# A change to a kernel

A Trainium2 kernel in raw Bass. Each change is traced through the code before it is run; then its result is given, and at the end why.

## The inputs

From the reference program:

~~~python
D_MODEL = 2048
BATCH = 1
SEQ = 256
DEPTH = 1
N_MEM = 256
MEM_HEADS = 4
MEM_HD = 256
BRANCH_WIDTH = 1024
MEM_WIDTH = MEM_HEADS * MEM_HD
HG_HEADS = 8
HG_DK = 128
HG_DV = 128
HG_WIDTH = HG_HEADS * HG_DK
HG_CHUNK = 64
MLA_HEADS = 8
MLA_Q_RANK = 512
MLA_KV_RANK = 512
MLA_NOPE = 128
MLA_ROPE = 64
MLA_V = 128
MLA_QK = MLA_NOPE + MLA_ROPE
MLA_WIDTH = MLA_HEADS * MLA_V
ROPE_THETA = 10000.0
Q_BLOCK = 128
N_BRANCH = 3
D_FF = -(-8 * D_MODEL // (3 * 256)) * 256
ALPHA = (2.0 * DEPTH) ** 0.25
BETA = (8.0 * DEPTH) ** -0.25
LN_EPS = 1e-5
RMS_EPS = 1e-6
IN_SPLITS = (HG_WIDTH, HG_WIDTH, HG_WIDTH, HG_WIDTH, HG_WIDTH,
             MLA_Q_RANK, MLA_KV_RANK, MLA_ROPE, MEM_WIDTH, N_BRANCH * D_MODEL)
IN_WIDTH = sum(IN_SPLITS)
kernel_name = "hybrid_hgrn2_mla_memory_deepnorm_encoder"
_drawn_inputs = setup_inputs
def setup_inputs(seed: int = 0) -> dict:
    key = jax.random.key(seed)
    ks = jax.random.split(key, 24)
    f32 = jnp.float32
    L = DEPTH
    def nrm(k, shape, scale):
        return jax.random.normal(k, shape, f32) * scale
    def gain(k, shape):
        return 1.0 + 0.02 * jax.random.normal(k, shape, f32)
    return {
        "x": nrm(ks[0], (BATCH, SEQ, D_MODEL), 1.0),
        "mem": nrm(ks[1], (BATCH, N_MEM, D_MODEL), 1.0),
        "positions": jnp.tile(jnp.arange(SEQ, dtype=jnp.int32)[None, :], (BATCH, 1)),
        "ln_emb_g": gain(ks[2], (D_MODEL,)),
        "ln_emb_b": nrm(ks[3], (D_MODEL,), 0.02),
        "hgrn_lb_logits": nrm(ks[4], (2, DEPTH + 1, HG_WIDTH), 0.5),
        "w_in": nrm(ks[5], (L, D_MODEL, IN_WIDTH), D_MODEL ** -0.5),
        "hgrn_norm_g": gain(ks[6], (L, HG_DV)),
        "mla_g_cq": gain(ks[7], (L, MLA_Q_RANK)),
        "mla_g_ckv": gain(ks[8], (L, MLA_KV_RANK)),
        "mla_w_uq": nrm(ks[9], (L, MLA_Q_RANK, MLA_HEADS * MLA_QK), MLA_Q_RANK ** -0.5),
        "mla_w_ukv": nrm(ks[10], (L, MLA_KV_RANK, MLA_HEADS * (MLA_NOPE + MLA_V)), MLA_KV_RANK ** -0.5),
        "mem_w_kv": nrm(ks[11], (L, D_MODEL, 2 * MEM_WIDTH), D_MODEL ** -0.5),
        "w_branch": nrm(ks[12], (L, N_BRANCH, BRANCH_WIDTH, D_MODEL), BETA * BRANCH_WIDTH ** -0.5),
        "w_o": nrm(ks[13], (L, D_MODEL, D_MODEL), BETA * D_MODEL ** -0.5),
        "ln1_g": gain(ks[14], (L, D_MODEL)),
        "ln1_b": nrm(ks[15], (L, D_MODEL), 0.02),
        "w_ffn_gate": nrm(ks[16], (L, D_MODEL, D_FF), D_MODEL ** -0.5),
        "w_ffn_up": nrm(ks[17], (L, D_MODEL, D_FF), D_MODEL ** -0.5),
        "w_ffn_down": nrm(ks[18], (L, D_FF, D_MODEL), BETA * D_FF ** -0.5),
        "ln2_g": gain(ks[19], (L, D_MODEL)),
        "ln2_b": nrm(ks[20], (L, D_MODEL), 0.02),
    }
def setup_inputs(seed=0):
    import zlib
    import numpy as np
    out = dict(_drawn_inputs(seed))
    spreads = {}
    factors = {'mem': 3.369,
     'ln_emb_b': 2.709,
     'hgrn_lb_logits': 8.0,
     'hgrn_norm_g': 177.424,
     'mla_g_cq': 8.0,
     'mla_g_ckv': 8.0,
     'mla_w_uq': 3.732,
     'mla_w_ukv': 3.011,
     'mem_w_kv': 3.171,
     'ln1_g': 2.673,
     'ln2_g': 24.731,
     'ln2_b': 24.382,
     'ln1_b': 6.073}
    for name, (base, spread) in spreads.items():
        noise = np.random.default_rng([zlib.crc32(name.encode()), seed]).standard_normal(out[name].shape)
        drawn = base * np.exp(spread * noise) if base else spread * noise
        out[name] = __import__('jax').numpy.asarray(drawn.astype(out[name].dtype))
    for name, factor in factors.items():
        out[name] = (out[name] * factor).astype(out[name].dtype)
    return out
~~~

## The kernel

This version passes the check below. Parts that the changes do not touch are left out, as marked.

~~~python
from contextlib import ExitStack
import numpy as np
import concourse.bass as bass
from concourse import mybir
F32 = mybir.dt.float32
F32R = mybir.dt.float32r
I32 = mybir.dt.int32
ALU = mybir.AluOpType
ACT = mybir.ActivationFunctionType
P = 128
D = 2048
T = 256
TT = T // P
KD = D // P
# ... lines 15 to 19 left out
NOPE, ROPE, VD = 128, 64, 128
HALF = ROPE // 2
MEM_HEADS, MEM_HD = 4, 256
DFF = 5632
KF = DFF // P
PIECE = 2048
FF_COLUMNS = DFF // 512
SQ = 32
QUADS = P // SQ
# ... lines 29 to 37 left out
PHASES = [("mem_k", 8), ("mem_v", 8), ("c_q", 4), ("c_kv", 4), ("f_fw", 8), ("f_bw", 8), ("q_hg", 8), ("i_hg", 8),
          ("uq_nope", 2), ("uq_rope", 1), ("uk", 2), ("uv", 2), ("k_rope", 1), ("q_mem", 8), ("g_hg", 8),
          ("gates", 48), ("branch", 24), ("w_o", 16), ("ffn", 88), ("down", 44)]
FIRST = {}
PIECES = 0
for _name, _count in PHASES:
# ... lines 44 to 50 stand in the diff
for _name, _count in PHASES:
    GROUP[_name] = _g
    _g += GROUPS[_name]
TWO_BY_256 = ("c_q", "c_kv", "gates", "branch", "ffn")
SPLIT = ("mem_k", "f_fw", "f_bw", "q_hg", "q_mem", "g_hg")
LOW = {}
for _name in SPLIT:
    for _k in range(GROUPS[_name]):
# ... lines 59 to 65 stand in the diff
EARLY_PARTS = [(n, HALF_PIECE * h) for n in range(EARLY) for h in range(2)]
MEM_PARTS = [slice(4 * c, 4 * c + 4) for c in range(4)]
# ... lines 68 to 70 left out
STATS_SLOT, NORM_SLOT = 6, 8
CONST_SLOT = 16
FOUR_BLOCKS = [FIRST["uq_nope"], FIRST["uq_nope"] + 1, FIRST["uq_rope"], FIRST["uk"], FIRST["uk"] + 1]
# ... lines 74 to 79 left out
class Nth:
    def __init__(self, c, i=None, step=0):
        self.c, self.i, self.step = c, i, step
    def __add__(self, k):
        return Nth(self.c + k, self.i, self.step)
    def at(self, m):
        assert self.step % m == 0
        return self.c % m
    def over(self, m):
        assert self.step % m == 0
        return self.c // m if self.i is None else self.i * (self.step // m) + self.c // m
    def value(self):
        return self.over(1)
def hg_count(pair, step):
    return 11 * pair + (step if step < 10 else 10)
def encoder_program(nc, stream, mem_t, x, pos, ln_rows, lb_logits, hg_gain, c_gains, inv_freq, identity, level_masks,
                    head_mask, out):
    scratch = nc.dram_tensor("scratch", (UNITS, P, 512), F32, kind="Internal").ap()
    h_scratch = nc.dram_tensor("h_scratch", (T, D), F32, kind="Internal").ap()
    turned_scratch = nc.dram_tensor("turned_scratch", (2, TT * QUADS, P, P), F32, kind="Internal").ap()
    merged_scratch = nc.dram_tensor("merged_scratch", (4, TT * QUADS, P, P), F32, kind="Internal").ap()
# ... lines 101 to 103 left out
    def at(name, kb, shape, dt=F32):
        return nc.alloc_sbuf_tensor_at(name, [P] + shape, dt, offset=base + int(kb * KB))
    raw = at("raw", 0, [4, PIECE])
    weight_lo = at("weight_lo", 0, [4, PIECE], F32R)
    weight_hi = at("weight_hi", 32, [4, PIECE], F32R)
    act_both = at("act_both", 64, [KD, 2, T], F32R)
    act_hi, act_lo = act_both[:, :, 0, :], act_both[:, :, 1, :]
# ... lines 111 to 147 left out
    k_rope = at("k_rope", 180, [2, T])
# ... lines 149 to 171 left out
    product = at("product", 128, [TT, 512])
    merged_blocks = at("merged_blocks", 136, [TT * QUADS, P])
# ... lines 174 to 185 stand in the diff
    lb = small[:, 32:48].rearrange("p (d h) -> p d h", d=2)
    lb_rest = small[:, 48:64].rearrange("p (d h) -> p d h", d=2)
# ... lines 188 to 200 left out
    with ExitStack() as ctx:
        pair = [ctx.enter_context(nc.psum_tensor(f"pair{i}", [P, 2, 512], F32)) for i in range(2)]
        side = [ctx.enter_context(nc.psum_tensor(f"side{i}", [P, 512], F32)) for i in range(4)]
        def sem(name):
            return ctx.enter_context(nc.semaphore(name))
# ... lines 206 to 211 left out
        piece_used = sem("piece_used")
        pair_free = [sem(f"pair_free{i}") for i in range(2)]
# ... lines 214 to 229 left out
        h_done = sem("h_done")
# ... lines 231 to 233 left out
        turned_l = sem("turned_l")
# ... lines 235 to 284 left out
        m_in = sem("m_in")
# ... lines 286 to 292 stand in the diff
        z_in = [sem(f"z_in{i}") for i in range(4)]
        rows1_in = sem("rows1_in")
        rows2_in = sem("rows2_in")
        ff_h = sem("ff_h")
        ff_l = sem("ff_l")
# ... lines 298 to 309 left out
        def raw_of(n):
            return (extra_raw if extra(n) else raw)[:, n.at(4), :]
# ... lines 312 to 315 left out
        def landed(n):
            if extra(n):
                return extra_in[n.at(4)], 16
            return raw_full[n.at(4)], (Nth(n.c // 4, n.i, n.step // 4).value() + (0 if past_extra(n) else 1) - (1 if n.at(4) < EARLY else 0)) * 16
        def past_extra(n):
# ... lines 321 to 326 stand in the diff
            g = g if isinstance(g, Nth) else Nth(g)
            eng.wait_ge(pair_free[g.at(2)], g.over(2) + 1)
# ... lines 329 to 332 left out
        def _(sp):
            def phase(name, pattern, **sizes):
                return stream[FIRST[name]:FIRST[name] + dict(PHASES)[name]].rearrange(pattern, **sizes)
# ... lines 336 to 367 left out
            def loads(a, b):
                rounds = (b - a) // 4
                if rounds > 1 and (b <= FIRST["c_q"] or FIRST["f_fw"] <= a and b <= FIRST["gates"]):
                    with sp.Fori(0, rounds) as i:
                        for j in range(4):
                            load(Nth(a + j, i, 4))
                    a += 4 * rounds
                for n in range(a, b):
                    load(Nth(n))
# ... lines 377 to 487 left out
            for j in (14, 10):
                load(Nth(first + j))
            fetch_z(3)
            for j in (15, 11):
                load(Nth(first + j))
# ... lines 493 to 524 stand in the diff
                    sp.wait_ge(out_rows, 4 * t + j + 1)
                    sp.dma_start(out[t * P:(t + 1) * P, part], z[:, t, part]).then_inc(out_done, 16)
            sp.wait_ge(out_done, 16 * 4 * TT)
        @block.gpsimd
        def _(pool):
            pool.memset(ones[:], 1.0).then_inc(ones_set, 1)
            def hg_pack_k(p, s):
                k = hg_count(p, s)
                dst = k_hat[:, k % 2]
# ... lines 534 to 537 left out
                if s == 11:
                    pool.wait_ge(hg_taken, hg_count(p, 9) + 1)
                    o = q_hg[:, 2 * p:2 * p + 2, :]
                    pool.tensor_tensor(dst, o, o, ALU.mult).then_inc(hg_packed_k, 1)
# ... lines 542 to 545 left out
                if s == 0:
                    pool.tensor_tensor(dst, pre_c[:], pre_d[:], ALU.add).then_inc(hg_packed_k, 1)
# ... lines 548 to 559 left out
        def _(act):
            steps = [0]
            def chain(ins):
                steps[0] += 1
                ins.then_inc(act_step, 1)
                act.wait_ge(act_step, steps[0])
            def split_hi(n):
                act.wait_ge(*landed(n))
                act.activation(hi_of(n), raw_of(n), ACT.Copy).then_inc(extra_h if extra(n) else h_ready, 1)
            def ended(n):
                act.wait_ge(piece_used, n.value() if isinstance(n, Nth) else n)
# ... lines 571 to 617 left out
            def load_table(func):
                act.activation(spare, hgain, func)
# ... lines 620 to 803 left out
            load_table(ACT.Silu)
# ... lines 805 to 829 stand in the diff
        @block.vector
        def _(dve):
            steps = [0]
            def chain(ins):
                steps[0] += 1
                ins.then_inc(dve_step, 1)
                dve.wait_ge(dve_step, steps[0])
            def split_lo(n):
                if extra(n):
                    dve.wait_ge(extra_h, n.c - FIRST["w_o"] - 11)
                else:
                    dve.wait_ge(h_ready, nth_split(n))
                dve.tensor_tensor(lo_of(n), raw_of(n), hi_of(n).bitcast(F32), ALU.subtract)\
                   .then_inc(extra_l if extra(n) else l_ready, 1)
# ... lines 844 to 878 left out
            def squares(blocks, t, rows, done):
                dst = blocks.rearrange("p (m t) (b k) -> p t k m b", t=TT, k=4)[:, t]
                ins = dve.transpose(dst, rows.rearrange("p (k m b) -> p k m b", k=4, m=QUADS))
                if t == TT - 1:
                    ins.then_inc(done, 1)
# ... lines 884 to 1201 left out
            dve.wait_ge(piece_used, n + 16)
# ... lines 1203 to 1208 left out
            norm_part(1, 2, z, ln1_rows, h_done)
            lo_of_turned(5, 8)
            norm_part(1, 3, z, ln1_rows, h_done)
# ... lines 1212 to 1250 stand in the diff
                zc = z[:, 1, c * 512:(c + 1) * 512]
                dve.tensor_tensor(zc, zc, ln2_rows[:, 0, c * 512:(c + 1) * 512], ALU.mult).then_inc(z_gained, 1)
            dve.wait_ge(tile_summed, 2)
            last_residual(g0 + 3, 4)
# ... lines 1255 to 1261 stand in the diff
            chain(dve.scalar_tensor_tensor(out=v, in0=v, scalar=mv[:, 1, 0:1], in1=ln2_rows[:, 0, 3 * 512:4 * 512],
                                           op0=ALU.subtract, op1=ALU.mult))
            invert_root(5)
            for c in LAST_ORDER[1]:
# ... lines 1266 to 1268 left out
                dve.scalar_tensor_tensor(out=z[:, 1, part], in0=side[c][:] if c < 3 else v, scalar=rstd[:, 1:2],
                                         in1=ln2_rows[:, 1, part], op0=ALU.mult, op1=ALU.add).then_inc(out_rows, 1)
        @block.tensor
        def _(pe):
            def begin(n):
                if extra(n):
                    pe.wait_ge(extra_l, n.c - FIRST["w_o"] - 11)
                else:
                    pe.wait_ge(l_ready, nth_split(n))
            def begin_group(g):
                g = g if isinstance(g, Nth) else Nth(g)
                if g.c >= 2:
                    wait_taken(pe, g + -2)
            def early_piece(n):
# ... lines 1283 to 1298 left out
                mm.then_inc(piece_used, 1)
            def features(n, bank, width, column, kts, k0, both, first, last):
# ... lines 1301 to 1304 left out
                for k in range(kts):
# ... lines 1306 to 1310 left out
                    if not opens:
                        mm = pe.matmul(halves, w_hi[:, k, f], both[:, a, :, :], start=False, stop=closes)
                return mm
            def features_by_three(n, out, width, column, kts, k0, hi, lo, first, last):
                w_hi = hi_of(n).rearrange("p (k c) -> p k c", c=width)
                w_lo = lo_of(n).rearrange("p (k c) -> p k c", c=width)
                for k in range(kts):
                    f = slice(column, column + P)
                    a = k0 + k
                    pe.matmul(out, w_hi[:, k, f], hi[:, a, :], start=first and k == 0, stop=False)
                    pe.matmul(out, w_hi[:, k, f], lo[:, a, :], start=False, stop=False)
# ... lines 1322 to 1328 stand in the diff
                begin(n)
                for t in tiles:
                    out = pair[g % 2][:, t, :].rearrange("p (h c) -> p h c", h=2)
                    for k in range(4):
                        tok = slice(t * P, (t + 1) * P)
                        pe.matmul(out, hi[:, k0 + k, tok], w_hi[:, k, :], start=first and k == 0, stop=False)
                        pe.matmul(out, hi[:, k0 + k, tok], w_lo[:, k, :], start=False, stop=False)
                        mm = pe.matmul(out, lo[:, k0 + k, tok], w_hi[:, k, :], start=False, stop=last and k == 3)
                return mm
            def f_piece(n, g, half, both):
# ... lines 1339 to 1343 left out
                mm.then_inc(piece_used, 1)
            def t_piece(n, g, quarter, quarters, hi, lo, between=None):
                if quarter == 0:
                    begin_group(g)
                g = g.at(2) if isinstance(g, Nth) else g
                first, last = quarter == 0, quarter == quarters - 1
                if between:
                    tokens(n, g, 4 * quarter, hi, lo, first, last, (0,))
                    between()
                    mm = tokens(n, g, 4 * quarter, hi, lo, first, last, (1,))
                else:
                    mm = tokens(n, g, 4 * quarter, hi, lo, first, last)
                mm.then_inc(piece_used, 1)
            def tile_by_tile(n, g, count, quarters, hi, lo, between=None):
# ... lines 1358 to 1364 stand in the diff
                                between(q)
                    if t == 0:
                        mm.then_inc(tile_summed, 1)
            def four_blocks(n, g, hi, lo, k0):
                begin(n)
                for b in range(4):
                    if b % 2 == 0:
                        begin_group(g + b // 2)
                    mm = features_by_three(n, pair[(g + b // 2) % 2][:, b % 2, 0:T], 512, b * P, 4, k0, hi, lo, True, True)
                    if b == 1:
                        mm.then_inc(two_blocks, 1)
                mm.then_inc(piece_used, 1)
            def turn(b, src, k0, rows):
# ... lines 1378 to 1381 left out
                if b >= 4:
                    pe.wait_ge(turned_l, k0 + b - 3)
# ... lines 1384 to 1535 left out
            tile_by_tile(FIRST["w_o"] + 16, GROUP["w_o"] + 3, 4, 4, act_hi, act_lo, turn_first_tile)
# ... lines 1537 to 1539 left out
            for t in range(TT):
                for q in range(4):
                    pe.wait_ge(turned_l, 8 + 4 * t + q + 1)
                    mm = tokens(Nth(n + q), g % 2, 4 * q, act_hi, act_lo, q == 0, q == 3, (t,))
                    if t == 1:
                        mm.then_inc(piece_used, 1)
                    if (t, q) in turn_after:
# ... lines 1547 to 1560 stand in the diff
            pe.wait_ge(mean_spread, 1)
            for c in range(3):
                pe.matmul(side[c][:], mean_diag[:], ln2_rows[:, 0, c * 512:(c + 1) * 512], start=False, stop=True)\
                  .then_inc(centred, 1)
def _pieces(inputs):
    w_in, w_uq, w_ukv = inputs["w_in"][0], inputs["mla_w_uq"][0], inputs["mla_w_ukv"][0]
    w_mem, w_branch, w_o = inputs["mem_w_kv"][0], inputs["w_branch"][0], inputs["w_o"][0]
    w_gate, w_up, w_down = inputs["w_ffn_gate"][0], inputs["w_ffn_up"][0], inputs["w_ffn_down"][0]
    at, begin = 0, {}
# ... lines 1570 to 1581 left out
    def tokens(w, c0, width, quarters=4):
        for c in range(c0, c0 + width, 512):
            for q in range(quarters):
                yield cut(w, 4 * q, 4, slice(c, c + 512))
# ... lines 1586 to 1603 left out
    yield cut(w_in, 0, KD, np.tile(begin["k_rope"] + np.arange(ROPE), 2))
# ... lines 1605 to 1621 left out
    stream = np.empty((PIECES, P, PIECE), np.float32)
    n = 0
    for n, piece in enumerate(_pieces(inputs)):
        stream[n] = piece
# ... lines 1626 to 1654 left out
~~~

## The check

Each version is built for the chip and then run in the instruction-level simulator with its race detector on. The run must end, and the outputs must be finite and agree with the reference within bounds. A version can fail by a data race, a semaphore race, a deadlock, NaN or inf, wrong values, a read of memory that it has not written, or a refusal by the build. The simulator fills memory that was never written with NaN and refuses most reads of bytes that still belong to an earlier tile.

## Change 1, to the kernel above

~~~diff
--- before.py
+++ after.py
@@ -44,7 +44,7 @@
     FIRST[_name] = PIECES
     PIECES += _count
 GROUPS = {"mem_k": 4, "mem_v": 2, "q_mem": 4, "g_hg": 4, "f_fw": 4, "f_bw": 4, "q_hg": 4, "i_hg": 2, "c_q": 1, "c_kv": 1,
-          "uq_nope": 4, "uq_rope": 2, "uk": 4, "uv": 2, "k_rope": 1, "gates": 12, "branch": 12, "w_o": 4, "ffn": 22,
+          "uq_nope": 4, "uq_rope": 2, "uk": 4, "uv": 2, "k_rope": 1, "gates": 12, "branch": 12, "w_o": 4, "ffn": 2,
           "down": 4}
 GROUP = {}
 _g = 0
@@ -59,7 +59,14 @@
         LOW[GROUP[_name] + _k] = len(LOW)
 U_KM, U_VM, U_QM, U_G, U_GATES = 0, 4, 8, 12, 16
 LOOK = 2
-FF_SLOT = 5
+BLOCKS, PLAIN, PRODUCTS, TAKEN = 5, 8, 14, 6
+RING_FFN = 8
+DOWN = FIRST["ffn"] + RING_FFN
+SKIPPED = FIRST["down"] - DOWN
+END = PIECES - SKIPPED
+W_A, W_D, W_B, W_E, W_F, W_H, W_G0, W_G1 = range(8)
+WEIGHT = (W_A, W_D, W_B, W_E, W_F, W_H, W_A, W_D, W_B, W_E, W_F, W_G0, W_G1, W_H)
+F_A5, F_S2, F_N4, F_S3 = range(4)
 EARLY = 3
 HALF_PIECE = PIECE // 2
 LAST_ORDER = ((0, 1, 2, 3), (3, 0, 1, 2))
@@ -174,12 +181,20 @@
     merged_land = at("merged_land", 140, [2, 4 * T])
     z = at("z", 196, [TT, D])
     ln1_rows = at("ln1_rows", 104, [2, D])
-    ff_hi = at("ff_hi", 104, [KF, T], F32R)
-    ff_lo = at("ff_lo", 148, [KF, T], F32R)
-    ff_land = at("ff_land", 96.5, [4 * T])
-    ff_blocks = at("ff_blocks", 192, [TT * QUADS, P])
-    silu = at("silu", 212, [TT, 512])
-    ff = at("ff", 216, [TT, 512])
+    ff_both = at("ff_both", 104, [FF_COLUMNS, 2, 4, T], F32R)
+    ff_blocks = at("ff_blocks", 216, [TT * QUADS, P])
+    ff_land = [at(f"ff_land{i}", kb, [4 * T]) for i, kb in enumerate((136, 140, 192, 208, 212))]
+    silu = at("silu", 208, [2, TT, 512])
+    sums = at("sums", 96.5, [3, 512])
+    sum_more = at("sum_more", 220, [512])
+    second = at("second", 56, [PIECE])
+    part_raw = at("part_raw", 104, [6, PIECE])
+    part_lo = at("part_lo", 104, [6, PIECE], F32R)
+    part_hi = at("part_hi", 152, [3, PIECE], F32R)
+    act_sum = at("act_sum", 136, [KD, T])
+    form_raw = at("form_raw", 176, [4, 8, P])
+    form_lo = at("form_lo", 176, [4, 8, P], F32R)
+    form_hi = at("form_hi", 192, [4, 8, P], F32R)
     def cols(a, b):
         return small[:, a:b]
     lbl = small[:, 0:32].rearrange("p (d l h) -> p d l h", d=2, l=2)
@@ -286,7 +301,25 @@
         ff_made = sem("ff_made")
         ff_turned = sem("ff_turned")
         ff_out = sem("ff_out")
-        ff_in = sem("ff_in")
+        ff_in = [sem(f"ff_in{i}") for i in range(5)]
+        part_in = [sem(f"part_in{i}") for i in range(8)]
+        part_sum = sem("part_sum")
+        part_h = sem("part_h")
+        part_l = sem("part_l")
+        part_used = sem("part_used")
+        bank_read = sem("bank_read")
+        first_copied = sem("first_copied")
+        plain_in = [sem(f"plain_in{i}") for i in range(3)]
+        plain_h = sem("plain_h")
+        plain_l = sem("plain_l")
+        plain_used = sem("plain_used")
+        gate_taken = sem("gate_taken")
+        act_summed = sem("act_summed")
+        form_made = sem("form_made")
+        form_h = sem("form_h")
+        form_l = sem("form_l")
+        z_out = sem("z_out")
+        z_back = sem("z_back")
         merged_sum = sem("merged_sum")
         merged_h = sem("merged_h")
         merged_l = sem("merged_l")
@@ -321,6 +354,29 @@
             return n.c >= FIRST["ffn"]
         def nth_split(n):
             return (n + (1 - EARLY - (EXTRA if past_extra(n) else 0))).value()
+        def part_of(w):
+            return part_raw[:, w, :] if w < W_G0 else raw[:, 3, :] if w == W_G0 else second[:]
+        def part_lo_of(w):
+            return part_lo[:, w, :] if w < W_G0 else weight_lo[:, 3, :] if w == W_G0 else weight_hi[:, 3, :]
+        def part_ready(eng, p, j):
+            w, s = WEIGHT[j], j // 6 if j < 12 else 1
+            first = 4 * (2 * p + s)
+            if w == W_D:
+                eng.wait_ge(part_sum, first + 1)
+            elif w == W_F:
+                eng.wait_ge(part_sum, first + 2)
+            elif w == W_B:
+                eng.wait_ge(part_sum, first + 3)
+            elif w == W_H:
+                eng.wait_ge(part_sum, first + 4)
+            else:
+                eng.wait_ge(part_in[w], 16 * ((p if w >= W_G0 else 2 * p + s) + 1))
+        def plain_slot(m):
+            return (m + 2) % 3
+        def s_pair(t):
+            return pair[GROUP["ffn"] % 2][:, t, :]
+        def plain_pair():
+            return pair[(GROUP["ffn"] + 1) % 2]
         def unit_at(n, later):
             return ATTN_SLOTS.index(n - later) if n - later in ATTN_SLOTS else None
         def wait_taken(eng, g):
@@ -493,32 +549,122 @@
             for r in range(2):
                 gain_and_bias(ln1_rows, 2, r, rows1_in)
                 load(Nth(FIRST["ffn"] + r))
-            loads(FIRST["ffn"] + 2, FIRST["ffn"] + 8)
+            loads(FIRST["ffn"] + 2, FIRST["ffn"] + 4)
+            def ffn_part(column, m, q):
+                half = 4 * 256
+                src = phase("ffn", "(c h m f) p e -> m f c p h e", h=2, m=2, f=2)[m, q // 2][column]
+                return src[:, :, q % 2 * half:(q % 2 + 1) * half]
+            def load_part(p, s, w):
+                c0 = 2 * p + 1
+                column, q = {W_A: (c0, s), W_B: (c0 + 1, s), W_E: (c0 + 1, 2 + s), W_G0: (c0, 2), W_G1: (c0, 3)}[w]
+                sp.dma_start(part_of(w).rearrange("p (h c) -> p h c", h=2), ffn_part(column, 1, q)).then_inc(part_in[w], 16)
+            def load_plain(p, j):
+                m = PLAIN * p + j
+                if m >= 3:
+                    sp.wait_ge(plain_used, m - 2)
+                sp.dma_start(raw[:, plain_slot(m), :].rearrange("p (h c) -> p h c", h=2),
+                             ffn_part(2 * p + 1 + j // 4, 0, j % 4)).then_inc(plain_in[plain_slot(m)], 16)
+            def load_down(m):
+                n = Nth(DOWN + m)
+                if m >= 4:
+                    sp.wait_ge(piece_used, n.c - 3)
+                sp.dma_start(raw_of(n), stream[FIRST["down"] + m]).then_inc(landed(n)[0], 16)
             def save_ff(c):
                 sp.wait_ge(ff_turned, c + 1)
                 sp.dma_start(ff_scratch[c].rearrange("m p e -> p m e"), ff_blocks[:]).then_inc(ff_out, 16)
             def fetch_ff(c):
+                i = c if c < 2 else 2 + (c - 2) % 3
                 sp.wait_ge(ff_out, 16 * (c + 1))
-                if c:
-                    sp.wait_ge(ff_l, c)
+                if c >= 5:
+                    sp.wait_ge(ff_l, c - 2)
                 for m in range(QUADS):
                     src = ff_scratch[c, TT * m:TT * m + TT].rearrange("t (i a) e -> a (t i) e", i=QUADS)
-                    dst = ff_land[SQ * m:SQ * m + SQ].rearrange("p (s e) -> p s e", e=P)
-                    sp.dma_start(dst, src).then_inc(ff_in, 16)
-            for c in range(1, 11):
-                for j in range(8):
-                    load(Nth(FIRST["ffn"] + 8 * c + j))
-                    if j == 4:
-                        save_ff(c - 1)
-                    if j == 5:
-                        fetch_ff(c - 1)
-            loads(FIRST["down"], FIRST["down"] + 4)
-            sp.wait_ge(piece_used, FIRST["down"])
+                    dst = ff_land[i][SQ * m:SQ * m + SQ].rearrange("p (s e) -> p s e", e=P)
+                    sp.dma_start(dst, src).then_inc(ff_in[i], 16)
+            first = FIRST["ffn"]
+            sp.wait_ge(piece_used, first)
+            load_part(0, 0, W_B)
+            load_part(0, 0, W_E)
+            loads(first + 4, first + 6)
+            sp.wait_ge(h_done, 16)
+            load_part(0, 0, W_A)
+            loads(first + 6, first + 8)
+            for t in range(TT):
+                sp.dma_start(h_scratch[t * P:(t + 1) * P, :], z[:, t, :]).then_inc(z_out, 16)
+            sp.wait_ge(piece_used, first + 5)
+            load_plain(0, 1)
+            sp.wait_ge(piece_used, first + 6)
+            load_plain(0, 2)
+            sp.wait_ge(piece_used, first + 7)
+            load_plain(0, 0)
+            sp.wait_ge(piece_used, first + 8)
+            load_part(0, 0, W_G0)
+            load_part(0, 1, W_G1)
+            for p in range(BLOCKS):
+                done = PRODUCTS * p
+                sp.wait_ge(part_used, done + 1)
+                load_part(p, 1, W_A)
+                save_ff(2 * p - 1 if p else 0)
+                load_plain(p, 3)
+                sp.wait_ge(part_used, done + 3)
+                load_part(p, 1, W_B)
+                if p:
+                    save_ff(2 * p)
+                load_plain(p, 4)
+                sp.wait_ge(part_used, done + 4)
+                load_part(p, 1, W_E)
+                load_plain(p, 5)
+                load_plain(p, 6)
+                if p == BLOCKS - 1:
+                    break
+                sp.wait_ge(part_used, done + 7)
+                load_part(p + 1, 0, W_A)
+                load_plain(p, 7)
+                sp.wait_ge(part_used, done + 9)
+                load_part(p + 1, 0, W_B)
+                sp.wait_ge(part_used, done + 10)
+                load_part(p + 1, 0, W_E)
+                load_plain(p + 1, 0)
+                sp.wait_ge(part_used, done + 12)
+                load_part(p + 1, 0, W_G0)
+                load_plain(p + 1, 1)
+                sp.wait_ge(part_used, done + 13)
+                load_part(p + 1, 1, W_G1)
+                load_plain(p + 1, 2)
+            load_plain(BLOCKS - 1, 7)
+            done = PRODUCTS * (BLOCKS - 1)
+            sp.wait_ge(plain_used, PLAIN * BLOCKS - 2)
+            load_down(0)
+            sp.wait_ge(part_used, done + 11)
+            fetch_ff(0)
+            fetch_ff(1)
+            sp.wait_ge(plain_used, PLAIN * BLOCKS - 1)
+            load_down(1)
+            sp.wait_ge(part_used, done + 13)
+            load_down(3)
+            sp.wait_ge(part_used, done + 14)
+            fetch_ff(2)
+            sp.wait_ge(plain_used, PLAIN * BLOCKS)
+            load_down(2)
+            save_ff(9)
+            fetch_ff(3)
+            sp.wait_ge(z_out, 32)
+            for t in range(TT):
+                sp.dma_start(z[:, t, :], h_scratch[t * P:(t + 1) * P, :]).then_inc(z_back, 16)
+            save_ff(10)
+            load_down(4)
+            sp.wait_ge(ff_turned, 11)
+            fetch_ff(4)
+            load_down(5)
+            fetch_ff(5)
+            for m in range(6, 11):
+                load_down(m)
+                fetch_ff(m)
             for r in range(2):
                 gain_and_bias(ln2_rows, 4, r, rows2_in)
-                load(Nth(FIRST["down"] + 4 + r))
-                (save_ff, fetch_ff)[r](10)
-            loads(FIRST["down"] + 6, PIECES)
+                load_down(11 + r)
+            for m in range(13, 44):
+                load_down(m)
             for t in range(TT):
                 for j, c in enumerate(LAST_ORDER[t]):
                     part = slice(c * 512, (c + 1) * 512)
@@ -805,25 +951,91 @@
             for b in (4, 5, 6, 7):
                 turned_part(b, 8)
             def round_ff(c):
-                act.wait_ge(ff_in, 16 * QUADS * (c + 1))
-                act.activation(ff_hi[:, 4 * c:4 * c + 4, :], ff_land[:].rearrange("p (t k) -> p k t", k=4), ACT.Copy).then_inc(ff_h, 1)
-            for c in range(11):
-                n, g = FIRST["ffn"] + 8 * c, GROUP["ffn"] + 2 * c
-                if c:
-                    load_table(ACT.Silu)
-                for j in range(0 if c else 1, 8):
-                    split_hi(Nth(n + 1 + LOOK + j))
-                    if j == 3:
-                        ended(n + 4)
-                        wait_taken(act, g - 1)
-                        act.activation(silu[:], pair[g % 2][:], ACT.Silu).then_inc(pair_free[g % 2], 1)
-                    if j == FF_SLOT and c:
-                        round_ff(c - 1)
-            n = FIRST["down"]
-            for m in range(n + 1 + LOOK, PIECES):
-                split_hi(Nth(m))
-                if m == n + 1 + LOOK + FF_SLOT:
-                    round_ff(10)
+                i = c if c < 2 else 2 + (c - 2) % 3
+                act.wait_ge(ff_in[i], 16 * QUADS * (1 if c < 2 else (c - 2) // 3 + 1))
+                if c < 6:
+                    act.wait_ge(part_used, PRODUCTS * (BLOCKS - 1) + (7, 8, 9, 10, 14, 14)[c])
+                if c == 4:
+                    act.wait_ge(ff_l, 2)
+                act.activation(ff_both[:, c, 0], ff_land[i][:].rearrange("p (t k) -> p k t", k=4), ACT.Copy)\
+                   .then_inc(ff_h, 1)
+            def part_split(p, j):
+                k = PRODUCTS * p + j
+                if k >= 3:
+                    act.wait_ge(part_used, k - 2)
+                part_ready(act, p, j)
+                act.activation(part_hi[:, k % 3, :], part_of(WEIGHT[j]), ACT.Copy).then_inc(part_h, 1)
+            def plain_split(p, j):
+                m = PLAIN * p + j
+                act.wait_ge(plain_in[plain_slot(m)], 16 * (m // 3 + 1))
+                act.activation(weight_hi[:, plain_slot(m), :], raw[:, plain_slot(m), :], ACT.Copy).then_inc(plain_h, 1)
+            def take_gate(p, k):
+                act.wait_ge(plain_used, PLAIN * p + 4 * k + 4)
+                if 2 * p + k:
+                    act.wait_ge(ff_turned, 2 * p + k)
+                act.activation(silu[:, k], plain_pair()[:], ACT.Silu).then_inc(gate_taken, 1)
+            def copy_first(p):
+                act.wait_ge(part_used, PRODUCTS * p + 7)
+                if p:
+                    act.wait_ge(ff_made, 4 * p - 3)
+                act.activation(sums[:, 0, :], side[0][:], ACT.Copy).then_inc(first_copied, 1)
+            def round_form(f):
+                act.wait_ge(form_made, f + 1)
+                if f == 1:
+                    act.wait_ge(z_out, 32)
+                act.activation(form_hi[:, f], form_raw[:, f], ACT.Copy).then_inc(form_h, 1)
+            n, g = FIRST["ffn"], GROUP["ffn"]
+            split_hi(Nth(n + 4))
+            split_hi(Nth(n + 5))
+            round_form(F_A5)
+            ended(n + 4)
+            wait_taken(act, g - 1)
+            act.activation(silu[:, 1], pair[g % 2][:], ACT.Silu).then_inc(pair_free[g % 2], 1)
+            split_hi(Nth(n + 6))
+            round_form(F_S2)
+            round_form(F_N4)
+            round_form(F_S3)
+            split_hi(Nth(n + 7))
+            for p in range(BLOCKS):
+                part_split(p, 0)
+                part_split(p, 1)
+                plain_split(p, 0)
+                if p:
+                    take_gate(p - 1, 1)
+                part_split(p, 2)
+                plain_split(p, 1)
+                part_split(p, 3)
+                part_split(p, 4)
+                plain_split(p, 2)
+                part_split(p, 5)
+                plain_split(p, 3)
+                part_split(p, 6)
+                part_split(p, 7)
+                plain_split(p, 4)
+                part_split(p, 8)
+                take_gate(p, 0)
+                part_split(p, 9)
+                plain_split(p, 5)
+                copy_first(p)
+                part_split(p, 10)
+                part_split(p, 11)
+                plain_split(p, 6)
+                part_split(p, 12)
+                part_split(p, 13)
+                plain_split(p, 7)
+            split_hi(Nth(DOWN))
+            round_ff(0)
+            split_hi(Nth(DOWN + 1))
+            round_ff(1)
+            take_gate(BLOCKS - 1, 1)
+            round_ff(2)
+            split_hi(Nth(DOWN + 2))
+            split_hi(Nth(DOWN + 3))
+            round_ff(3)
+            for m in range(4, 44):
+                split_hi(Nth(DOWN + m))
+                if m < FF_COLUMNS:
+                    round_ff(m)
             load_table(ACT.Sqrt)
             for k in (4, 5):
                 root(k)
@@ -1212,39 +1424,174 @@
             lo_of_turned(6, 8)
             lo_of_turned(7, 8)
             def lo_of_ff(c):
+                i = c if c < 2 else 2 + (c - 2) % 3
                 dve.wait_ge(ff_h, c + 1)
-                dve.tensor_tensor(ff_lo[:, 4 * c:4 * c + 4, :], ff_land[:].rearrange("p (t k) -> p k t", k=4),
-                                  ff_hi[:, 4 * c:4 * c + 4, :].bitcast(F32), ALU.subtract).then_inc(ff_l, 1)
+                dve.tensor_tensor(ff_both[:, c, 1], ff_land[i][:].rearrange("p (t k) -> p k t", k=4),
+                                  ff_both[:, c, 0].bitcast(F32), ALU.subtract).then_inc(ff_l, 1)
             def turn_ff(c):
-                dve.wait_ge(ff_made, c + 1)
                 if c:
+                    dve.wait_ge(ff_made, 2 * c)
                     dve.wait_ge(ff_out, 16 * c)
                 for t in range(TT):
-                    squares(ff_blocks[:], t, ff[:, t, :], ff_turned)
-            for c in range(11):
-                n, g = FIRST["ffn"] + 8 * c, GROUP["ffn"] + 2 * c
-                for j in range(0 if c else 1, 8):
-                    split_lo(Nth(n + 1 + LOOK + j))
-                    if j == 0:
-                        turn_ff(c - 1)
-                    if j == FF_SLOT and c:
-                        lo_of_ff(c - 1)
-                dve.wait_ge(piece_used, n + 8)
-                wait_taken(dve, g)
-                dve.tensor_tensor(ff[:], pair[(g + 1) % 2][:], silu[:], ALU.mult).then_inc(ff_made, 1)
-                dve.wait_ge(ff_made, c + 1)
-                dve.sem_inc(pair_free[(g + 1) % 2], 1)
-            n = FIRST["down"]
+                    squares(ff_blocks[:], t, silu[:, (c + 1) % 2, t, :], ff_turned)
+            def part_split(p, j):
+                dve.wait_ge(part_h, PRODUCTS * p + j + 1)
+                w = WEIGHT[j]
+                dve.tensor_tensor(part_lo_of(w), part_of(w), part_hi[:, (PRODUCTS * p + j) % 3, :].bitcast(F32),
+                                  ALU.subtract).then_inc(part_l, 1)
+            def plain_split(p, j):
+                m = PLAIN * p + j
+                dve.wait_ge(plain_h, m + 1)
+                dve.tensor_tensor(weight_lo[:, plain_slot(m), :], raw[:, plain_slot(m), :],
+                                  weight_hi[:, plain_slot(m), :].bitcast(F32), ALU.subtract).then_inc(plain_l, 1)
+            def used(p, s, first, second):
+                if 2 * p + s:
+                    dve.wait_ge(part_used, PRODUCTS * p + first if s else PRODUCTS * (p - 1) + second)
+            def sum_t1(p, s):
+                dve.wait_ge(part_in[W_A], 16 * (2 * p + s + 1))
+                dve.wait_ge(part_in[W_B], 16 * (2 * p + s + 1))
+                used(p, s, 2, 8)
+                dve.tensor_tensor(part_of(W_D), part_of(W_A), part_of(W_B), ALU.add).then_inc(part_sum, 1)
+            def sum_t2(p, s):
+                dve.wait_ge(part_in[W_E], 16 * (2 * p + s + 1))
+                dve.wait_ge(part_sum, 4 * (2 * p + s) + 1)
+                used(p, s, 5, 11)
+                dve.tensor_tensor(part_of(W_F), part_of(W_D), part_of(W_E), ALU.add).then_inc(part_sum, 1)
+            def sum_t3(p, s):
+                dve.tensor_tensor(part_of(W_B), part_of(W_B), part_of(W_E), ALU.add).then_inc(part_sum, 1)
+            def sum_t4(p, s):
+                w = (W_G0, W_G1)[s]
+                dve.wait_ge(part_in[w], 16 * (p + 1))
+                dve.wait_ge(part_sum, 4 * (2 * p + s) + 2)
+                used(p, s, 6, 14)
+                dve.tensor_tensor(part_of(W_H), part_of(W_F), part_of(w), ALU.add).then_inc(part_sum, 1)
+            def take_sums(p):
+                first, x1, x2, x3 = sums[:, 0, :], sums[:, 1, :], sums[:, 2, :], sum_more[:]
+                dve.wait_ge(first_copied, p + 1)
+                dve.wait_ge(part_used, PRODUCTS * p + 11)
+                dve.tensor_tensor(x3, first, s_pair(0), ALU.add).then_inc(bank_read, 1)
+                dve.wait_ge(bank_read, TAKEN * p + 1)
+                dve.tensor_tensor(x1, x3, side[2][:], ALU.add).then_inc(bank_read, 1)
+                dve.wait_ge(bank_read, TAKEN * p + 2)
+                chain(dve.tensor_tensor(x2, side[1][:], x1, ALU.subtract))
+                dve.tensor_tensor(x3, side[1][:], x3, ALU.subtract).then_inc(bank_read, 1)
+                dve.wait_ge(bank_read, TAKEN * p + 3)
+                dve.tensor_tensor(x3, x3, side[3][:], ALU.add).then_inc(bank_read, 1)
+            def gate_first(p):
+                x0 = sums[:, 0, :]
+                dve.wait_ge(part_used, PRODUCTS * p + 13)
+                dve.tensor_tensor(x0, x0, side[0][:], ALU.add).then_inc(bank_read, 1)
+                dve.wait_ge(gate_taken, 2 * p + 1)
+                dve.wait_ge(bank_read, TAKEN * p + 5)
+                dve.tensor_tensor(silu[:, 0, 0, :], x0, silu[:, 0, 0, :], ALU.mult).then_inc(ff_made, 1)
+            def gate_second(p):
+                x1 = sums[:, 1, :]
+                dve.wait_ge(part_used, PRODUCTS * p + 14)
+                dve.tensor_tensor(x1, x1, s_pair(1), ALU.add).then_inc(bank_read, 1)
+                dve.wait_ge(bank_read, TAKEN * p + 6)
+                dve.tensor_tensor(silu[:, 0, 1, :], x1, silu[:, 0, 1, :], ALU.mult).then_inc(ff_made, 1)
+            def gate_others(p):
+                dve.wait_ge(gate_taken, 2 * p + 2)
+                dve.wait_ge(bank_read, TAKEN * p + 4)
+                dve.tensor_tensor(silu[:, 1, 0, :], sum_more[:], silu[:, 1, 0, :], ALU.mult).then_inc(ff_made, 1)
+                dve.tensor_tensor(silu[:, 1, 1, :], sums[:, 2, :], silu[:, 1, 1, :], ALU.mult).then_inc(ff_made, 1)
+            def lo_of_form(f):
+                dve.wait_ge(form_h, f + 1)
+                dve.tensor_tensor(form_lo[:, f], form_raw[:, f], form_hi[:, f].bitcast(F32), ALU.subtract).then_inc(form_l, 1)
+            n, g = FIRST["ffn"], GROUP["ffn"]
+            a11, a12 = act_sum[:, 0:8, 0:P], act_sum[:, 8:16, 0:P]
+            a21, a22 = act_sum[:, 0:8, P:T], act_sum[:, 8:16, P:T]
+            split_lo(Nth(n + 4))
+            dve.wait_ge(turned_l, 16)
+            dve.tensor_tensor(act_sum[:], act_hi.bitcast(F32), act_lo.bitcast(F32), ALU.add).then_inc(act_summed, 1)
+            split_lo(Nth(n + 5))
+            dve.wait_ge(act_summed, 1)
+            dve.tensor_tensor(form_raw[:, F_A5], a21, a22, ALU.subtract).then_inc(form_made, 1)
+            dve.wait_ge(form_made, 1)
+            dve.tensor_tensor(form_raw[:, F_S2], form_raw[:, F_A5], a11, ALU.subtract).then_inc(form_made, 1)
+            dve.wait_ge(form_made, 2)
+            dve.tensor_tensor(form_raw[:, F_N4], form_raw[:, F_S2], a12, ALU.add).then_inc(form_made, 1)
+            dve.tensor_tensor(form_raw[:, F_S3], a11, a21, ALU.subtract).then_inc(form_made, 1)
+            split_lo(Nth(n + 6))
+            lo_of_form(F_A5)
+            sum_t1(0, 0)
+            split_lo(Nth(n + 7))
+            part_split(0, 0)
+            lo_of_form(F_S3)
+            sum_t2(0, 0)
+            part_split(0, 1)
+            for p in range(BLOCKS):
+                if p:
+                    sum_t1(p, 0)
+                    part_split(p, 0)
+                    gate_first(p - 1)
+                    sum_t2(p, 0)
+                    part_split(p, 1)
+                    gate_second(p - 1)
+                sum_t3(p, 0)
+                plain_split(p, 0)
+                if p:
+                    turn_ff(2 * p - 1)
+                else:
+                    dve.wait_ge(piece_used, n + 8)
+                    wait_taken(dve, g)
+                    dve.tensor_tensor(silu[:, 1], plain_pair()[:], silu[:, 1], ALU.mult).then_inc(pair_free[(g + 1) % 2], 1)
+                    wait_taken(dve, g + 1)
+                    turn_ff(0)
+                    lo_of_form(F_N4)
+                    lo_of_form(F_S2)
+                sum_t4(p, 0)
+                if p:
+                    gate_others(p - 1)
+                part_split(p, 2)
+                plain_split(p, 1)
+                if p:
+                    turn_ff(2 * p)
+                part_split(p, 3)
+                part_split(p, 4)
+                plain_split(p, 2)
+                part_split(p, 5)
+                plain_split(p, 3)
+                sum_t1(p, 1)
+                part_split(p, 6)
+                sum_t2(p, 1)
+                part_split(p, 7)
+                sum_t3(p, 1)
+                plain_split(p, 4)
+                sum_t4(p, 1)
+                part_split(p, 8)
+                part_split(p, 9)
+                plain_split(p, 5)
+                part_split(p, 10)
+                part_split(p, 11)
+                plain_split(p, 6)
+                part_split(p, 12)
+                part_split(p, 13)
+                plain_split(p, 7)
+                take_sums(p)
+            p = BLOCKS - 1
+            split_lo(Nth(DOWN))
+            lo_of_ff(0)
+            gate_first(p)
+            gate_second(p)
+            split_lo(Nth(DOWN + 1))
+            lo_of_ff(1)
+            turn_ff(9)
+            gate_others(p)
+            lo_of_ff(2)
+            split_lo(Nth(DOWN + 2))
+            turn_ff(10)
+            split_lo(Nth(DOWN + 3))
+            lo_of_ff(3)
             g0 = GROUP["down"]
-            for m in range(n + 1, PIECES - LOOK):
-                split_lo(Nth(m + LOOK))
-                if m == n + 1:
-                    turn_ff(10)
-                if m == n + 1 + FF_SLOT:
-                    lo_of_ff(10)
-                if (m - n) % 11 == 0:
-                    c = (m - n) // 11 - 1
-                    dve.wait_ge(piece_used, m)
+            for m in range(4, 44):
+                split_lo(Nth(DOWN + m))
+                if m < FF_COLUMNS:
+                    lo_of_ff(m)
+                if m in (13, 24, 35):
+                    c = (m - 2) // 11 - 1
+                    dve.wait_ge(z_back, 32)
+                    dve.wait_ge(piece_used, DOWN + 11 * (c + 1))
                     residual(g0 + c, c)
             dve.wait_ge(rows2_in, 32)
             for c in range(3):
@@ -1255,7 +1602,7 @@
             invert_root(4)
             for c in LAST_ORDER[0]:
                 norm_part(0, c, z, ln2_rows, out_rows)
-            dve.wait_ge(piece_used, PIECES)
+            dve.wait_ge(piece_used, END)
             last_residual(g0 + 3, 5)
             dve.tensor_scalar(mean_diag[:], ident[:], mv[:, 1, 0:1], -1.0, ALU.mult, ALU.mult).then_inc(mean_spread, 1)
             v = z[:, 1, 3 * 512:4 * 512]
@@ -1322,7 +1669,7 @@
                     mm = pe.matmul(out, w_lo[:, k, f], hi[:, a, :], start=False, stop=last and k == kts - 1)
                 return mm
             def tokens(n, g, k0, hi, lo, first, last, tiles=(0, 1)):
-                two = any(0 <= n.c - FIRST[name] < dict(PHASES)[name] for name in TWO_BY_256)
+                two = n.c < DOWN and any(0 <= n.c - FIRST[name] < dict(PHASES)[name] for name in TWO_BY_256)
                 columns = "p (h k c) -> p k h c" if two else "p (k h c) -> p k h c"
                 w_hi = hi_of(n).rearrange(columns, h=2, c=256)
                 w_lo = lo_of(n).rearrange(columns, h=2, c=256)
@@ -1358,7 +1705,9 @@
                 for t in range(TT):
                     for q in range(quarters - count, quarters):
                         m = n - quarters + q
-                        mm = tokens(Nth(m), g, 4 * q, hi, lo, q == 0, q == quarters - 1, (t,))
+                        by_group = hi is None
+                        mm = tokens(Nth(m), g, 0 if by_group else 4 * q, ff_both[:, q, 0] if by_group else hi,
+                                    ff_both[:, q, 1] if by_group else lo, q == 0, q == quarters - 1, (t,))
                         if t == 1:
                             mm.then_inc(piece_used, 1)
                             if between:
@@ -1547,14 +1896,101 @@
                         turn(turn_after[t, q], z, 8, h_done)
             for j in range(4, 8):
                 t_piece(Nth(n + j), g + j // 4, j % 4, 4, act_hi, act_lo)
-            with pe.Fori(1, 11) as i:
-                for j in range(8):
-                    t_piece(Nth(n + j, i, 8), Nth(g + j // 4, i, 2), j % 4, 4, act_hi, act_lo)
-            for j in range(41):
-                if j < 11:
-                    pe.wait_ge(ff_l, j + 1)
-                t_piece(Nth(FIRST["down"] + j), GROUP["down"] + j // 11, j % 11, 11, ff_hi, ff_lo)
-            tile_by_tile(PIECES, GROUP["down"] + 3, 3, 11, ff_hi, ff_lo)
+            def product(p, j, out, hi, lo):
+                s = 0 if j < 6 or j == 11 else 1
+                pe.wait_ge(part_l, PRODUCTS * p + j + 1)
+                w_hi = part_hi[:, (PRODUCTS * p + j) % 3, :].rearrange("p (h k c) -> p k h c", h=2, c=256)
+                w_lo = part_lo_of(WEIGHT[j]).rearrange("p (h k c) -> p k h c", h=2, c=256)
+                out = out.rearrange("p (h c) -> p h c", h=2)
+                for k in range(4):
+                    a = 4 * s + k
+                    pe.matmul(out, hi[:, a, :], w_hi[:, k], start=(j < 6 or j == 11) and k == 0, stop=False)
+                    pe.matmul(out, hi[:, a, :], w_lo[:, k], start=False, stop=False)
+                    mm = pe.matmul(out, lo[:, a, :], w_hi[:, k], start=False, stop=j >= 6 and j != 11 and k == 3)
+                mm.then_inc(part_used, 1)
+            def plain(p, j):
+                m, q = PLAIN * p + j, j % 4
+                if q == 0:
+                    if m:
+                        pe.wait_ge(gate_taken, m // 4)
+                    else:
+                        wait_taken(pe, GROUP["ffn"] + 1)
+                pe.wait_ge(plain_l, m + 1)
+                w_hi = weight_hi[:, plain_slot(m), :].rearrange("p (h k c) -> p k h c", h=2, c=256)
+                w_lo = weight_lo[:, plain_slot(m), :].rearrange("p (h k c) -> p k h c", h=2, c=256)
+                for t in range(TT):
+                    out, tok = plain_pair()[:, t, :].rearrange("p (h c) -> p h c", h=2), slice(t * P, (t + 1) * P)
+                    for k in range(4):
+                        a = 4 * q + k
+                        pe.matmul(out, act_hi[:, a, tok], w_hi[:, k], start=q == 0 and k == 0, stop=False)
+                        pe.matmul(out, act_hi[:, a, tok], w_lo[:, k], start=False, stop=False)
+                        mm = pe.matmul(out, act_lo[:, a, tok], w_hi[:, k], start=False, stop=q == 3 and k == 3)
+                mm.then_inc(plain_used, 1)
+            a11 = act_hi[:, 0:8, 0:P], act_lo[:, 0:8, 0:P]
+            a12 = act_hi[:, 8:16, 0:P], act_lo[:, 8:16, 0:P]
+            a22 = act_hi[:, 8:16, P:T], act_lo[:, 8:16, P:T]
+            a5, s2, n4, s3 = ((form_hi[:, f], form_lo[:, f]) for f in (F_A5, F_S2, F_N4, F_S3))
+            bank1, bank5, bank7, bank3 = (side[i][:] for i in range(4))
+            bank6, bank4 = s_pair(0), s_pair(1)
+            for p in range(BLOCKS):
+                if p:
+                    pe.wait_ge(bank_read, TAKEN * (p - 1) + 5)
+                product(p, 0, bank1, *a11)
+                if p:
+                    pe.wait_ge(bank_read, TAKEN * (p - 1) + 3)
+                else:
+                    pe.wait_ge(form_l, 1)
+                product(p, 1, bank5, *a5)
+                plain(p, 0)
+                if p:
+                    pe.wait_ge(bank_read, TAKEN * (p - 1) + 2)
+                else:
+                    pe.wait_ge(form_l, 2)
+                product(p, 2, bank7, *s3)
+                plain(p, 1)
+                if p:
+                    pe.wait_ge(bank_read, TAKEN * (p - 1) + 4)
+                else:
+                    pe.wait_ge(form_l, 3)
+                product(p, 3, bank3, *n4)
+                if p:
+                    pe.wait_ge(bank_read, TAKEN * (p - 1) + 1)
+                else:
+                    pe.wait_ge(form_l, 4)
+                    wait_taken(pe, GROUP["ffn"])
+                product(p, 4, bank6, *s2)
+                plain(p, 2)
+                if p:
+                    pe.wait_ge(bank_read, TAKEN * (p - 1) + 6)
+                product(p, 5, bank4, *a22)
+                plain(p, 3)
+                product(p, 6, bank1, *a11)
+                product(p, 7, bank5, *a5)
+                plain(p, 4)
+                product(p, 8, bank7, *s3)
+                product(p, 9, bank3, *n4)
+                plain(p, 5)
+                product(p, 10, bank6, *s2)
+                pe.wait_ge(first_copied, p + 1)
+                product(p, 11, bank1, *a12)
+                plain(p, 6)
+                product(p, 12, bank1, *a12)
+                product(p, 13, bank4, *a22)
+                plain(p, 7)
+            g = GROUP["down"]
+            for m in range(41):
+                c, q = m // 11, m % 11
+                if q == 0:
+                    begin_group(g + c)
+                if m == 0:
+                    pe.wait_ge(bank_read, TAKEN * BLOCKS)
+                if m == 11:
+                    pe.wait_ge(gate_taken, 2 * BLOCKS)
+                if m < FF_COLUMNS:
+                    pe.wait_ge(ff_l, m + 1)
+                tokens(Nth(DOWN + m), g + c, 0, ff_both[:, q, 0], ff_both[:, q, 1], q == 0, q == 10)\
+                    .then_inc(piece_used, 1)
+            tile_by_tile(END, GROUP["down"] + 3, 3, 11, None, None)
             for c in range(3):
                 pe.wait_ge(z_gained, c + 1)
                 pe.matmul(side[c][:], ident[:], z[:, 1, c * 512:(c + 1) * 512], start=True, stop=False)
~~~

### Trace

1. The diff, in order.
- GROUPS: "ffn" 22 becomes 2, so GROUP["down"] moves.
- Constants: BLOCKS 5, PLAIN 8, PRODUCTS 14, RING_FFN 8, DOWN, END, WEIGHT and the form indices; FF_SLOT goes.
- SBUF: ff_both 104, ff_blocks 216, five ff_land, silu 208, sums 96.5, sum_more 220, second 56, part_raw/part_lo 104, part_hi 152, act_sum 136, form_raw/form_lo 176, form_hi 192.
- Semaphores: ff_in becomes five; part_*, plain_*, form_*, bank_read, gate_taken, z_out, z_back are added.
- Helpers: part_ready, plain_slot, s_pair, plain_pair.
- SP: part, plain and down loads, z saved to h_scratch and restored, ff saves and fetches.
- ACT: rounding of parts, forms and ff, the gates, copy_first.
- DVE: weight sums, take_sums, gate products, turn_ff, lo_of_ff, residual timing, END.
- PE: tokens' `two`, tile_by_tile with ff_both, 14 products per block on side[0..3] and one pair, plain on the other pair, 44 down pieces.

2. Piece numbers. The counts before ffn are 8+8+4+4+32 = 56, then 8 to 64, then 8+8+48+24+16 = 104, so FIRST["ffn"] = 168. DOWN = 176 and FIRST["down"] = 256. SKIPPED = 80, PIECES = 300 and END = 220 = 176 + 44. 176 % 4 = 0, so down piece m uses raw slot m % 4.

3. Do down loads overwrite live ring slots? Plain m = 37, 38, 39 sit in slots (m+2)%3 = 0, 1, 2. `load_down(0)` follows plain_used 38, which ends m = 37. `load_down(1)` follows 39 and `load_down(2)` follows 40. Slot 3 is W_G0, last used by j = 11, and W_G1 lies in weight_hi slot 3, last used by j = 12. `sp.wait_ge(part_used, done + 13)` covers both. The ring holds up.

4. Part slots, 8 KB each: W_A 104, W_D 112, W_B 120, W_E 128, W_F 136, W_H 144. ff_both column c occupies 104+8c to 112+8c. round_ff waits for part_used 56 + (7, 8, 9, 10, 14, 14)[c]. Those end W_A (j=6), W_D (7), W_B (8), W_E (9), and all products for W_F and W_H. Columns 6 to 8 replace part_hi (152 to 176) and columns 9, 10 replace form_raw (176 to 192), after product 70, which c = 4 already awaited. No live operand is lost.

5. Can column 4 (136 to 144) destroy ff_land[0] and ff_land[1] (136, 140)? ACT waits `act.wait_ge(ff_l, 2)`, so both lows have been taken. fetch_ff(0) and fetch_ff(1) wait for part_used 56+11, the last use of W_F as weight. The last DVE reader of W_F, sum_t4(4,1), precedes part_split(4,8) on the FIFO queue, and part_l from it gates that count.

6. The initial overlaps. ln1_rows occupies 104 to 120. W_B and W_E lie above it, and W_A is loaded only after `sp.wait_ge(h_done, 16)`. act_sum (136 to 152) is read by the form subtractions before sum_t2(0,0) writes W_F; part_split(0,0) and lo_of_form(F_S3) stand between, the latter waiting for form_h 4, hence form_made 4. This order is kept.

7. z is `at("z", 196, [TT, D])`: 2 x 2048 x 4 = 16384 bytes, so 196 to 212. Row tile 0 is 196 to 204 and tile 1 is 204 to 212. form_hi (192 to 208) and silu (208 to 216) lie over it. Is z saved before they overwrite it? form_hi[0] is 192 to 196, outside z. silu[:, 1] is 212 to 216, also outside. round_form(1) holds `act.wait_ge(z_out, 32)` before form_hi[1], and take_gate(0,0), which writes silu[:, 0] at 208, comes later on ACT. The save protects z going out.

8. Coming back, which bytes of z are free? SP restores with `sp.dma_start(z[:, t, :], h_scratch[...]).then_inc(z_back, 16)`. form_hi has finished with part_used 70. silu[:, 0] is last read by turn_ff(9), since (9+1)%2 = 0, and save_ff(9) waits for ff_turned 10. These two tenants have gone.

9. The landing tiles are the third tenant. ff_land is 4 KB each at 136, 140, 192, 208, 212. fetch_ff(3) has i = 2 + (3-2)%3 = 3, so it writes 208 to 212. That equals z[:, 1, 1024:2048], since 204 + 4 = 208. Is anything between this fetch and the restore? The lines are:
`fetch_ff(3)`
`sp.wait_ge(z_out, 32)`
`for t in range(TT): sp.dma_start(z[:, t, :], ...)`.
z_out reached 32 during block 0, as round_form(1) needed it. There is no wait on ff_in[3], ff_h or ff_l. The four DMAs of fetch_ff(3) and the t = 1 restore write the same bytes with nothing ordering them. The Trainium skill on DMA says that DMAs of one issuing engine or queue are not ordered by it, and only a completion semaphore orders them.

10. Is the reader ordered instead? round_ff(3) waits `ff_in[3]` at 64 and reads 208 to 212; lo_of_ff(3) reads it again after ff_h 4. The restore waits for neither, so it can replace ff column 3 with h before or during those reads. A second conflict follows: fetch_ff(6) has i = 2 + 4%3 = 3 and writes 208 to 212 again, and fetch_ff(9) has i = 2 + 7%3 = 3. Each waits for ff_l c-2 but never for z_back. The residual then reads z, behind `dve.wait_ge(z_back, 32)`, and finds ff values in z[:, 1, 1024:2048]. Even a lucky order gives wrong rows for tokens 128 to 255.

11. Could the other tiles do likewise? ff_land[2] is 192 to 196, directly below z, and ff_land[4] is 212 to 216, directly above. fetch_ff(4) waits for ff_turned 11, which ends the last read of silu[:, 1]. Only index 3 collides.

12. PSUM reuse in the blocks. take_sums reads s_pair(0), side[2], side[1] and side[3], raising bank_read to 6p+4; gate_first gives 6p+5 and gate_second 6p+6. PE waits for 5 before bank1, 3 before bank5, 2 before bank7, 4 before bank3, 1 before bank6 and 6 before bank4. Product 11 restarts bank1 after `first_copied`. Each bank is covered. DVE reaches gate_first(p-1) after part_split(p,0), while PE's product(p,0) waits on it; product(p,0) needs nothing later from DVE, so no cycle shows there.

13. Weighing. The run reaches the end of the fifth block without a fault in the printed lines. There the restore of z and fetch_ff(3) write 208 to 212 with no semaphore between them, on every schedule. The wrong values of step 10 come later and from the same overlap, so the race detector should speak first, naming ff_land3 and z. The forecast is a data race.

Verdict before the run: it fails with a data race (chance of passing: 3 in 100).

### Result

The version failed with a data race.

~~~text
RaceCondition: Single-core race (core 0)
WRITE(z_116) without proper synchronization with prior op WRITE(ff_land3_123) that updates ff_in3 to 16, but this WRITE only waited on ff_in3 >= 0. Both are SDMA packets (numbered per (queue, engine) ring, over the whole run, in the order their producers registered them): prior is packets on HWDGE queue of SP (qSPDynamicHW) engines 0,1,2,3,4,5,6,7,8,9,10,11,12,13,14,15 (#355 on engine 0); current is packets on HWDGE queue of SP (qSPDynamicHW) engines 0,1,2,3,4,5,6,7,8,9,10,11,12,13,14,15 (#360 on engine 0): the two DMAs spray these bytes over their engines differently (or the simulator does no [cut]
Prior Instruction I-801 :  SP DMACopy wait:S[ff_out]>=64 out=[dt.float32@ff_land3_123_set:[[1024, 32], [128, 8], [1, 128]]] in=[dt.float32@ff_scratch_set+393216:[[128, 32], [4096, 8], [1, 128]]] queue=qSPDynamicHW mode=Copy oob_is_err=True cce_op=AluOpType.bypass single_packet=False ant_dge_precooked=True  update:S[ff_in3]+=16
Current Instruction I-807 :  SP DMACopy out=[dt.float32@z_116_set+2048:[[4096, 128], [1, 2048]]] in=[dt.float32@h_scratch_set+262144:[[2048, 128], [1, 2048]]] queue=qSPDynamicHW mode=Copy oob_is_err=True cce_op=AluOpType.bypass single_packet=False ant_dge_precooked=True  update:S[z_back]+=16
~~~

## Trying a fix

Step 9 found this fault: `z_116+2048` to `h_scratch` packet #360 is the t = 1 restore, racing `ff_land3_123` packet #355. Moving `ff_land[3]` to 96.5 also removes step 10's later overwrites, which waiting on `ff_in[3]` alone would leave.

~~~diff
--- before.py
+++ after.py
@@ -184,5 +184,5 @@
     ff_both = at("ff_both", 104, [FF_COLUMNS, 2, 4, T], F32R)
     ff_blocks = at("ff_blocks", 216, [TT * QUADS, P])
-    ff_land = [at(f"ff_land{i}", kb, [4 * T]) for i, kb in enumerate((136, 140, 192, 208, 212))]
+    ff_land = [at(f"ff_land{i}", kb, [4 * T]) for i, kb in enumerate((136, 140, 192, 96.5, 212))]
     silu = at("silu", 208, [2, TT, 512])
     sums = at("sums", 96.5, [3, 512])
~~~

The tile now takes 96.5 to 100.5, `sums` rows 0 and 1. Their last readers are `gate_first(4)` and `gate_second(4)`; `turn_ff(9)` waits for `ff_made` 18, and `save_ff(9)` for `ff_turned` 10, before `fetch_ff(3)`. `sums[:, 2, :]` starts at 100.5, untouched. The old `ff_land` used the same bytes, so an unprinted tenant there is unlikely. The main risk is a second fault in the down phase, which has not yet run; its counts appear consistent. Chance of passing: 86 in 100.

The patched version passed the check.

The pass confirms that moving index 3 off `z` cures the fault; no wait was added and nothing of the change was given up, though the patched version was not run on a chip. The forecast's guess about an unprinted tenant rested on left-out lines; no clash showed. Its "down phase, which has not yet run" is false: `split_lo(Nth(DOWN))` and `lo_of_ff(0)` precede `turn_ff(9)`, whose count `fetch_ff(3)` follows. Its words "`z_116+2048` to `h_scratch`" give the copy backwards: the restore reads `h_scratch` and writes `z`.

## Why change 1 failed

The rule comes from the Trainium skill's page on DMA: in one queue of one engine a later write is not ordered after an earlier write, and nothing orders writes across engines; only a completion wait does. Before the change `ff_land` lay at 96.5, clear of `z`, and none of the ffn tiles that the diff replaces lay over `z`. A chip would be harmed, since step 10's later fetches leave no lucky order (not run).

The trace in hindsight. The forecast of a data race was right. Steps 9 and 10 decided it.

Two steps have false words. Step 5: "The last DVE reader of W_F, sum_t4(4,1)". It is `part_split(4, 10)`, since WEIGHT[10] is W_F; part_used 56 + 11 = 67 still follows it through part_l. Step 9: "z_out reached 32 during block 0". ACT's `round_form(F_S2)` waits for it before the block loop, ahead of `part_split(0, 0)`.

Step 10's second fault, the later fetches over `z`, is absent from the patched version, because tile 3 no longer shares bytes with `z`. The PSUM reading of step 12 is consistent with the pass.

To carry over. When a tile is saved to DRAM so that its bytes can be lent out, list every tenant of those bytes at the restore and afterwards, each landing index of a rotating buffer included. Order the restore after every tenant's last access: after a DMA's write through a wait for its completion, directly or along a chain of waits, since one issuing queue does not order two writes, and after the engines' last read of what it brought. Let no tenant return while the restored data is still needed.
